# A change to a kernel

A Trainium2 kernel in raw Bass. Each change is traced through the code before it is run; then its result is given, and at the end why.

## The inputs

From the reference program:

~~~python
D_MODEL = 1024
BATCH = 1
SEQ = 512
DEPTH = 1
DEC_BATCH = 8
DEC_SEQ = 1
PAST_LEN = 512
PAGE_SIZE = 128
HEAD_DIM = 64
HEADS_PER_GROUP = 4
DIL_GROUPS = ((128, 1), (512, 4), (2048, 16))
N_ATT_GROUPS = len(DIL_GROUPS)
ATT_WIDTH = N_ATT_GROUPS * HEADS_PER_GROUP * HEAD_DIM
ATT_OUT = HEADS_PER_GROUP * HEAD_DIM
QBLOCK = 128
POOL_WINDOWS = (2, 4, 8, 16)
N_POOL_GROUPS = len(POOL_WINDOWS)
POOL_WIDTH = D_MODEL // 2
POOL_GROUP = POOL_WIDTH // N_POOL_GROUPS
POOL_BUF = max(POOL_WINDOWS) - 1
SSM_WIDTH = D_MODEL // 2
SSM_GROUP_CH = 16
SSM_GROUPS = SSM_WIDTH // SSM_GROUP_CH
SSM_STATE = 64
N_BRANCH = 3
IN_COLS = 3 * ATT_WIDTH + POOL_WIDTH + SSM_WIDTH + N_BRANCH * D_MODEL
SPLIT_POINTS = (ATT_WIDTH, 2 * ATT_WIDTH, 3 * ATT_WIDTH,
                3 * ATT_WIDTH + POOL_WIDTH, 3 * ATT_WIDTH + POOL_WIDTH + SSM_WIDTH)
D_FF = ((8 * D_MODEL + 3 * 256 - 1) // (3 * 256)) * 256
ALPHA = (2 * DEPTH) ** 0.25
BETA = (8 * DEPTH) ** -0.25
LN_EPS = 1e-5
~~~

The reference program's inputs, by name, type and shape:

~~~text
x_prompt: float32 [1, 512, 1024]
x_sample: float32 [8, 1, 1024]
cache_k_w128: float32 [1, 8, 128, 4, 64]
cache_v_w128: float32 [1, 8, 128, 4, 64]
cache_k_w512: float32 [1, 8, 512, 4, 64]
cache_v_w512: float32 [1, 8, 512, 4, 64]
cache_k_w2048: float32 [1, 8, 512, 4, 64]
cache_v_w2048: float32 [1, 8, 512, 4, 64]
state_pool: float32 [1, 8, 15, 512]
state_ssm_re: float32 [1, 8, 32, 64]
state_ssm_im: float32 [1, 8, 32, 64]
w_in: float32 [1, 1024, 6400]
pool_w: float32 [1, 4, 128, 128]
pool_scale: float32 [1, 512]
ssm_lambda_re: float32 [1, 32, 64]
ssm_lambda_im: float32 [1, 32, 64]
ssm_b_re: float32 [1, 32, 64, 16]
ssm_b_im: float32 [1, 32, 64, 16]
ssm_c_re: float32 [1, 32, 16, 64]
ssm_c_im: float32 [1, 32, 16, 64]
ssm_d: float32 [1, 512]
ssm_log_step: float32 [1, 32]
ssm_w_glu: float32 [1, 512, 512]
w_br_att: float32 [1, 256, 1024]
w_br_pool: float32 [1, 512, 1024]
w_br_ssm: float32 [1, 512, 1024]
w_out: float32 [1, 1024, 1024]
ln1_g: float32 [1, 1024]
ln1_b: float32 [1, 1024]
ffn_w_gate: float32 [1, 1024, 2816]
ffn_w_up: float32 [1, 1024, 2816]
ffn_w_down: float32 [1, 2816, 1024]
ln2_g: float32 [1, 1024]
ln2_b: float32 [1, 1024]
~~~

## The kernel

This version passes the check below. Parts that the changes do not touch are left out, as marked.

~~~python
import math
from contextlib import ExitStack
import numpy as np
import concourse.bass as bass
from concourse import mybir
F32 = mybir.dt.float32
F32R = mybir.dt.float32r
I32 = mybir.dt.int32
ALU = mybir.AluOpType
ACT = mybir.ActivationFunctionType
AX = mybir.AxisListType
P = 128
D = 1024
SEQ, DEC = 512, 8
T = SEQ + DEC
# ... lines 16 to 22 left out
DILATION = (1, 4, 16)
PAST = 512
BACK = 128
POOL_W = (2, 4, 8, 16)
PBUF = 15
COL_K, COL_V, COL_POOL, COL_SSM, COL_GATE = 768, 1536, 2304, 2816, 3328
NT = SEQ // P
CH = 8
NC = SEQ // CH
ALPHA = 2.0 ** 0.25
EPS = 1e-5
BIG = 1e30
ROUND = 1.5 * 2.0 ** 23
SLOPE = [[2.0 ** (-8.0 * (4 * g + h + 1) / 12) for h in range(HEADS)] for g in range(N_GROUPS)]
PAN_SSM, PAN_POOL, PAN_POOLG, PAN_POOLB, PAN_QKV = 0, 4, 8, 16, 24
PAN_GLU, PAN_SSMBR, PAN_ATTG, PAN_ATTB, PAN_OUT = 42, 46, 62, 70, 72
PAN_FF, PAN_DOWN, PAN_END = 80, 124, 156
OUT_ATTB, OUT_OUT = PAN_ATTB, PAN_ATTB + 8
READ_FF = (OUT_OUT + 4) // 2
DOWN_K = (6, 6, 5, 5)
RAW, RING = 2, 4
POOL_ADDS = (1, 3)
SP_LAG = 8
LOOK = 3
def panel_blocks(p):
    if PAN_POOLB <= p < PAN_QKV or PAN_GLU <= p < PAN_SSMBR:
        return 4
    if PAN_SSMBR <= p < PAN_ATTG:
        return 8 if p % 2 == 0 else 4
    if p >= PAN_DOWN:
        return DOWN_K[(p - PAN_DOWN) % 4]
    return 8
def qkv_panel(p):
    n = p - PAN_QKV
# ... lines 57 to 66 stand in the diff
ATT_STEPS = [(h, i) for h in range(HEADS) for i in reversed(range(NT))]
def keys_of(g, i):
    return [kt for kt in range(NT) if kt <= i and (g or kt >= i - 1)]
def quads_of(n):
    blocks = [(g, kt) for g in range(N_GROUPS) for kt in keys_of(g, ATT_STEPS[n][1])]
    return [blocks[m:m + 4] for m in range(0, len(blocks), 4)]
def inner_steps():
    out = {}
    slots = [(p, k) for p in range(PAN_QKV + 9, PAN_ATTB) for k in range(panel_blocks(p))]
    where = 0
    for hc in range(2):
        if hc:
            where = slots.index((PAN_GLU, 0))
        parts = [[("v_tokens", hc, i)] for i in range(NT)] + [[("k_tokens", hc, i)] for i in range(NT)]
        steps = range(8 * hc, 8 * hc + 8)
        for n in list(steps) + [None]:
            before = None if n == steps[0] else (steps[-1] if n is None else n - 1)
            lead = [] if before is None else [("normalise", before)]
            if n is not None:
                parts += [lead + [("scores", n, 0)], [("scores", n, 1)], [("scores", n, 2)], []]
                lead = [("exp", n)]
            if before is not None:
                m = len(quads_of(before))
                if n is None:
                    parts += [lead + [("probs", before, 0)]]
                    lead = []
                else:
                    parts += [[("probs", before, 0)]]
                parts += [[("probs", before, j)] for j in range(1, m)] + [lead + [("probs", before, m)]]
# ... lines 96 to 100 left out
        assert slots[where - 1] < (PAN_GLU, 0) or hc and slots[where - 1] < (PAN_DEC, 0)
    out[PAN_DEC, 0], out[PAN_DEC, 3], out[PAN_DEC + 1, 0] = [("decode_rep", 0)], [("decode_rep", 1)], [("decode_rep", 2)]
    out[PAN_DEC + 1, 3] = [("decode_own", 0)]
    at = slots.index((PAN_DEC + 2, 0))
# ... lines 105 to 112 left out
def build(nc, ins, outs):
# ... lines 114 to 122 left out
    with ctx:
        ctx.enter_context(nc.allow_non_contiguous_dma(reason="per-feature vectors: one element per partition"))
        place = [((nc.sbuf_base + 31) // 32) * 32]
        def at(name, shape, dt, offset=None):
            size = 4 * int(np.prod(shape[1:]))
            where = place[0] if offset is None else offset
            if offset is None:
                place[0] += (size + 31) // 32 * 32
            return nc.alloc_sbuf_tensor_at(name, shape, dt, offset=where)
        def region(size):
            where = place[0]
            place[0] += (size + 31) // 32 * 32
            return where
        raw = at("raw", [P, RAW, 1024], F32)
        w_hi = at("w_hi", [P, RING, 1024], F32R)
        w_lo = at("w_lo", [P, RING, 1024], F32R)
        r_xhi, r_xlo = region(4 * KD * T), region(4 * KD * T)
        x_hi = at("x_hi", [P, KD, T], F32R, r_xhi)
        x_lo = at("x_lo", [P, KD, T], F32R, r_xlo)
        r_z = region(4 * KD * T)
        z = at("z", [P, KD, T], F32, r_z)
        tg = at("tg", [P, 2, T], F32)
        tw = at("tw", [P, 2, T], F32)
        ident = at("ident", [P, P], F32)
        ones = at("ones", [P, P], F32)
# ... lines 148 to 154 stand in the diff
        small = at("small", [P, 64], F32)
        pt32 = at("pt32", [P, 3, 32], F32, r_dec + 2560)
        diag32 = at("diag32", [32, 3, 32], F32, r_dec + 2944)
        s32 = at("s32", [P, 3, 32], F32, r_dec + 3328)
        stage_dec = at("stage_dec", [32, 512], F32)
        ln1g, ln1b, ln2g, ln2b = (vecs[:, 8 * n:8 * n + 8] for n in range(4))
        pscale, dskip = vecs[:, 32:36], vecs[:, 36:40]
        dexp = at("dexp", [P, 3, 2, 3, 32], F32, r_dec + 3712)
        hfin = at("hfin", [P, 2, 36], F32)
        rotk = at("rotk", [P, 6, 2, 16], F32)
# ... lines 165 to 172 stand in the diff
        bp = at("bp", [P, 2, 4, CH, 32], F32, r1)
        bt = [at(f"bt{n}", [P, 4, 2, P], F32, r1 + 8192 + 4096 * n) for n in range(2)]
        cp = [at(f"cp{m}", [P, CH + 1, 2, 4, 32], F32, (r1 + 16384, r3)[m]) for m in range(2)]
        kbd = [at(f"kbd{m}", [P, CH, P], F32, (r1 + 25600, r3 + 9216)[m]) for m in range(2)]
        bpc = tg[:, :, :].rearrange("p a b -> p (a b)")[:, 0:CH * P].rearrange("p (k n q c) -> p k n q c", k=CH, n=2, q=4)
        cpc = at("cpc", [P, CH + 1, 2, 4, 16], F32, r_dec)
        t1 = at("t1", [P, 1024], F32, r1 + 29696)
# ... lines 180 to 188 stand in the diff
        dec0 = [at("dec00", [P, 4, NC], F32, r4 + 10752), dec01]
        vsb = at("vsb", [P, 4, 2 * 72], F32, r4 + 11776)
        wrot = at("wrot", [P, 2, 4, NC], F32, r4 + 14080)
        grot = at("grot", [P, 2, 4, NC], F32, r4 + 16128)
        hst = at("hst", [P, 2, 4, 73], F32, r4 + 18176)
        st_out = at("st_out", [36, 2, P], F32, r4 + 20512)
        bbar = at("bbar", [P, 2, 16, 16], F32, r_y)
        cc = at("cc", [P, 2, 16, 16], F32, r_y + 2048)
        h0 = at("h0", [P, 2, DEC, 16], F32, r_y + 4096)
        par = at("par", [P, 34, 16], F32, r_y + 5120)
        braw = at("braw", [P, 2, 16, 16], F32, r1 + 16384)
        craw = at("craw", [P, 2, 4, 2, E], F32, r1 + 18432)
        h0raw = at("h0raw", [P, 2, P], F32, r1 + 22528)
        lrow = at("lrow", [16, 3, P], F32, r1 + 23552)
        srow = at("srow", [16, 2], F32, r1 + 25088)
        u_ssm = at("u_ssm", [P, 4, T], F32, r_u)
        yp_hi = at("yp_hi", [P, 4, T], F32R, r2)
        yp_lo = at("yp_lo", [P, 4, T], F32R, r2 + 8320)
        ys_hi = at("ys_hi", [P, 4, T], F32R, r3)
        ys_lo = at("ys_lo", [P, 4, T], F32R, r3 + 8320)
        q_t = at("q_t", [P, 2, 3, T], F32, r1)
        k_t = at("k_t", [P, 2, 3, T], F32, r1 + 12480)
        v_t = at("v_t", [P, 3, T], F32, r1 + 24960)
        reps = [at("qrep", [32, 3, 256], F32, r1 + 31232), at("krep", [32, 3, 256], F32, r4 + 16384),
                at("vrep", [32, 3, 256], F32, r4 + 19456)]
        v_tok = at("v_tok", [P, NT, 3, 256], F32, r2)
        k_tok = at("k_tok", [P, NT, 3, P], F32, r2 + 12288)
        ya_hi = at("ya_hi", [P, 2, T], F32R, r_y)
        ya_lo = at("ya_lo", [P, 2, T], F32R, r_y + 4160)
        cbuf = [at(f"cbuf{n}", [P, DEC, 256], F32, b) for n, b in enumerate((r1, r1 + 8192, r1 + 16384, r4, r4 + 8192))]
        cbuf.append(cbuf[0])
        tga = at("tga", [P, KD, T], F32, r2)
        td = at("td", [P, 3, 512], F32, r4 + 14336)
        sc = at("sc", [P, 2, 1280], F32, r4)
        ptr = at("ptr", [P, 2, 512], F32, r4 + 10240)
        tdi = at("tdi", [P, 512], I32, r4)
        m_hi = at("m_hi", [P, KD, T], F32R, r1)
        m_lo = at("m_lo", [P, KD, T], F32R, r1 + 16640)
        assert r1 + 33280 <= r2
        f_hi = at("f_hi", [P, KF, T], F32R, r1)
        f_lo = at("f_lo", [P, KF, T], F32R, r1 + 45760)
        (L_SHIFT, L_ACC, L_ACCQ, L_SQ, L_RSTD, L_OFF, L_MEAN) = (0, 1, 2, 3, 5, 6, 7)
        lnr = at("lnr", [P, 8, T], F32, r2)
        ztok = at("ztok", [P, NT, D], F32, r_xhi)
        zdec = at("zdec", [DEC, D], F32, r_xlo)
        gb = at("gb", [P, 2, D], F32, r1 + 91520)
# ... lines 235 to 241 stand in the diff
        def rows(a):
            return a.rearrange("p (h t) -> p h t", h=2)
        sems = {}
        def sem(name):
            if name not in sems:
                sems[name] = ctx.enter_context(nc.semaphore(name))
            return sems[name]
        raw_full = [sem(f"raw_full{n}") for n in range(RAW)]
        hi_done, lo_done = sem("hi_done"), sem("lo_done")
        panel_done = sem("panel_done")
        drained = [sem(f"drained{n}") for n in range(4)]
        x_in, par_in, vec_in = sem("x_in"), sem("par_in"), sem("vec_in")
        consts = sem("consts")
        def w_view(w):
            return w[0].rearrange("(k p) n -> p k n", p=P)
        v_in, v_out, v_glu = w_view(w_in), w_view(w_out), w_view(w_glu)
        v_bra, v_brp, v_brs = w_view(w_br_att), w_view(w_br_pool), w_view(w_br_ssm)
        v_gate, v_up, v_down = w_view(w_gate), w_view(w_up), w_view(w_down)
# ... lines 260 to 284 left out
        def _(sp):
            def load(p, slot, src, blocks, wait, rows_of=None):
                if wait is not None:
                    sp.wait_ge(lo_done, wait)
                dst = raw[:, slot, 0:blocks * P].rearrange("p (k n) -> p k n", k=rows_of or blocks)
                sp.dma_start(dst, src).then_inc(raw_full[slot], 16)
            sent = {}
            def store(dst, src, name):
                sent[name] = sent.get(name, 0) + 16
                sp.dma_start(dst, src).then_inc(sem(name), 16)
# ... lines 295 to 297 left out
                (lrow[:, 0, :], lam_re[0].rearrange("(a g) p -> a (g p)", g=2)),
                (lrow[:, 1, :], lam_im[0].rearrange("(a g) p -> a (g p)", g=2)),
                (srow[:, :], log_step[0].rearrange("(a g) -> a g", g=2)),
            ]
            for n, (b, c, h) in enumerate(((b_re, c_re, ssm_re), (b_im, c_im, ssm_im))):
                loads.append((braw[:, n, :, :], b[0].rearrange("(a g) p h -> (g p) a h", g=2)))
                for m in range(2):
                    loads.append((craw[:, n, :, m, :], c[0].rearrange("(t g) h p -> (g h) t p", t=4)))
                loads.append((h0raw[:, n, :], h[0].rearrange("b (a g) p -> (b a) (g p)", g=2)))
            for dst, src in loads:
                sp.dma_start(dst, src).then_inc(par_in, 16)
            assert len(loads) == N_PAR
            loads = [(spool[:, :], state_pool[0].rearrange("b r c -> (b r) c")),
                     (poolw[:, :, :], pool_w[0].rearrange("g c e -> c g e")),
                     (dskip, ssm_d[0].rearrange("(k p) -> p k", p=P)),
                     (pscale, pool_scale[0].rearrange("(k p) -> p k", p=P))]
            for n, vec in enumerate((ln1_g, ln1_b, ln2_g, ln2_b)):
                loads.append((vecs[:, 8 * n:8 * n + 8], vec[0].rearrange("(k p) -> p k", p=P)))
            for dst, src in loads:
# ... lines 317 to 323 stand in the diff
                        sp.dma_start(ust[ct][32 * a:32 * a + 32, q, :, 0:NC],
                                     u_ssm[r, ct, 0:SEQ].rearrange("p (j s c) -> p j s c", j=2, s=4)[:, :, 3 - a, :]
                                     ).then_inc(sem(f"stacked{ct}"), 16)
                    sp.dma_start(ust[ct][0:32, q, 1, NC:], u_ssm[r, ct, SEQ:T]).then_inc(sem(f"stacked{ct}"), 16)
            def cache_load(n):
                g, cache = n % 3, (cache_k, cache_v)[n // 3]
                keys, step = (P, DILATION[g]) if g < 2 else (PAST // DILATION[2], DILATION[2])
                src = cache[g][0].rearrange("b (r s) h e -> r s b (h e)", s=step)[:, 0]
                sp.dma_start(cbuf[n][0:keys, :, :], src).then_inc(sem(f"cache_in{n}"), 16)
            for p in range(RAW, PAN_OUT):
                load(p, p % RAW, panel_source(p), panel_blocks(p), p - RAW + 1, 2 if p >= PAN_ATTB else None)
                for step in AFTER.get(p - SP_LAG, []) + [x for k in range(8) for x in INNER.get((p - SP_LAG, k), [])]:
                    if step[0] == "ssm_out":
                        ct = step[1]
                        sp.wait_ge(sem("state_staged"), ct + 1)
                        for n, (prompt, sample) in enumerate(((ssmre_p, ssmre_s), (ssmim_p, ssmim_s))):
                            store(prompt[0, 0].rearrange("(a g) p -> a (g p)", g=2)[4 * ct:4 * ct + 4], st_out[0:4, n, :],
                                  f"state_sent{ct}")
                            store(sample[0].rearrange("b (a g) p -> b a (g p)", g=2)[:, 4 * ct:4 * ct + 4],
                                  st_out[4:36, n, :], f"state_sent{ct}")
                    if step == "pool_old":
                        sp.wait_ge(sem("pool_staged"), 1)
                        store(pool_p[0, 0], stage_dec[0:PBUF, :], "pool_sent")
                        store(pool_s[0].rearrange("b s c -> (b s) c"), stage_dec[PBUF:PBUF + DEC, :], "pool_sent")
                    if step[0] in ("v_tokens", "k_tokens"):
                        name, hc, i = step
                        sp.wait_ge(sem(name), NT * hc + i + 1)
                        c = slice(P * hc, P * hc + P)
                        for g in range(N_GROUPS):
                            if g or i == NT - 1:
                                dst = (vp, kp)[name == "k_tokens"][g][0, 0].rearrange("t h e -> t (h e)")
                                t0 = 0 if g == 0 else P * i
                                store(dst[t0:t0 + P, c], k_tok[:, i, g, :] if name == "k_tokens" else v_tok[:, i, g, c],
                                      f"{name}_sent{hc}")
                if p == 10:
                    sp.wait_ge(drained[0], 2)
                    sp.wait_ge(drained[1], 2)
# ... lines 361 to 369 stand in the diff
                    for n in range(5):
                        cache_load(n)
                if p == PAN_DEC + 8:
                    sp.wait_ge(sem("reps_done"), 3)
                    for g in range(N_GROUPS):
                        store(ks[g][0].rearrange("b s h e -> b (s h e)"), reps[1][0:32:4, g, :], "reps_sent")
                        store(vs[g][0].rearrange("b s h e -> b (s h e)"), reps[2][0:32:4, g, :], "reps_sent")
                if p == PAN_DEC + 10:
                    sp.wait_ge(sem("cache_scored"), 1)
                    cache_load(5)
            with sp.Fori(0, KD // 2) as i:
                for j in range(2):
                    load(None, j, v_out[:, :, bass.ds(i * (2 * P) + P * j, P)], 8, i * 2 + (PAN_OUT + j - RAW + 1))
            sp.wait_ge(sem("decode_done"), 1)
            sp.wait_ge(sem("reps_sent"), 16 * 2 * N_GROUPS)
            for n, vec in enumerate((ln2_g, ln2_b)):
                sp.dma_start(gb[:, n, :], vec[0].unsqueeze(0).broadcast_to([P, D])).then_inc(sem("gb_in"), 16)
            with sp.Fori(0, KF) as i:
                for j, view in enumerate((v_gate, v_up)):
                    load(None, j, view[:, :, bass.ds(i * P, P)], 8, i * 2 + (PAN_FF + j - RAW + 1))
            with sp.Fori(0, KD) as i:
                k0 = 0
                for j, blocks in enumerate(DOWN_K):
                    load(None, j % 2, v_down[:, k0:k0 + blocks, bass.ds(i * P, P)], blocks, i * 4 + (PAN_DOWN + j - RAW + 1))
                    k0 += blocks
            for i in range(NT + 1):
                if i in POOL_ADDS:
                    sp.wait_ge(sem("y_added_pool"), POOL_ADDS.index(i) + 1)
                else:
                    sp.wait_ge(sem("y_added"), len([n for n in range(i + 1) if n not in POOL_ADDS]))
# ... lines 400 to 403 left out
            for name, value in sent.items():
                sp.wait_ge(sem(name), value)
        @block.gpsimd
        def _(pool):
# ... lines 408 to 422 left out
            for g, w in enumerate(POOL_W):
                link(nc.gpsimd.affine_select(out=wsel[:, g, :], in_=ones[:, 0:DEC], compare_op=ALU.is_ge, fill=0.0,
                                             base=-(PBUF - w + 1), pattern=[[-PBUF, DEC]], channel_multiplier=1))
                link(nc.gpsimd.affine_select(out=wsel[:, g, :], in_=wsel[:, g, :], compare_op=ALU.is_ge, fill=0.0,
                                             base=PBUF - 1, pattern=[[PBUF, DEC]], channel_multiplier=-1))
# ... lines 428 to 464 left out
            for n, t in enumerate(POOL_ADDS):
# ... lines 466 to 468 left out
        def _(pe):
# ... lines 470 to 473 left out
            def multiply(slot, blocks, hi, lo, out_pair, k0=0, first=True, last=True, inner=None,
                         ready=None, middle=None):
                for k in range(blocks):
# ... lines 477 to 479 left out
                    for m, (w, x) in enumerate(((wh, hi), (wh, lo), (wl, hi))):
# ... lines 481 to 504 left out
            for c in range(KD):
                ins = tr(ps[:, 0, DEC * c:DEC * c + DEC], xstok[0:DEC, P * c:P * c + P])
# ... lines 507 to 521 left out
            def ssm_prep(ct):
                m = ct % 2
                pe.wait_ge(sem("spread"), ct + 1)
                if ct == 0:
                    pe.wait_ge(sem("par_read"), 3)
                    pe.wait_ge(sem("psum_old_read"), 1)
                    pe.wait_ge(sem("pool_staged"), 1)
                else:
                    pe.wait_ge(sem("v_copied"), ct)
                    pe.wait_ge(sem("k_copied"), ct)
                if ct == 2:
                    pe.wait_ge(sem("pool_scaled"), 4)
                if ct >= 2:
                    pe.wait_ge(sem("y_read"), ct - 1)
                    pe.wait_ge(sem("state_staged"), ct - 1)
                for n in range(2):
                    for k in range(CH):
                        q, half = k // 2, k % 2
                        ins = tr(ps[:, 4 + 2 * n + q // 2, P * (k % 4):P * (k % 4) + P],
                                 bp[:, n, q, 4 * half:4 * half + 4, :].rearrange("p k c -> p (k c)"))
                ins.then_inc(sem("bt_turned"), 1)
                pe.wait_ge(sem("bt_copied"), ct + 1)
                for q in range(4):
                    for n in range(2):
                        ins = mm(ps[32 * q:32 * q + 32, 4, 0:256], bp[:, n, q, 0, :], cp[m][:, 0:CH, n, q, :],
                                 start=n == 0, stop=n == 1)
                ins.then_inc(sem("k_formed"), 1)
            def ssm_in(ct):
                pe.wait_ge(sem(f"stacked{ct}"), 16 * 20)
                for q in range(4):
                    for n in range(2):
                        c = 144 * (q % 2) + 72 * n
                        mm(ps[:, 6 + q // 2, c:c + 72], bt[n][:, q, 0, :], ust[ct][:, q, 1, :],
                           start=True, stop=False, skip_group_check=True)
                        ins = mm(ps[:, 6 + q // 2, c:c + NC], bt[n][:, q, 1, :], ust[ct][:, q, 0, 0:NC],
                                 start=False, stop=True, skip_group_check=True)
                ins.then_inc(sem("v_formed"), 1)
            def ssm_out(ct):
# ... lines 560 to 569 left out
                for j in range(CH):
                    mm(ps[:, 4, NC * j:512], kbd[m][:, j, :], u_ssm[:, ct, 0:NC * (CH - j)],
                       start=j == 0, stop=False, skip_group_check=True)
                for t in range(CH):
                    for n in range(2):
                        for q in range(4):
                            r = slice(32 * q, 32 * q + 32)
                            mm(ps[r, 4, NC * t:NC * t + NC], cp[m][:, t + 1, n, q, :], hst[:, n, q, 0:NC],
                               start=False, stop=n == 1, skip_group_check=True)
                for q in range(4):
                    for n in range(2):
                        ins = mm(ps[32 * q:32 * q + 32, 5, 0:DEC], cp[m][:, 0, n, q, :], hst[:, n, q, 65:73],
# ... lines 582 to 586 left out
            def pool_old():
# ... lines 588 to 592 left out
                for g in range(4):
                    ins = mm(ps[:, 4, DEC * g:DEC * g + DEC], spool[0:120, P * g:P * g + P], wsel[0:120, g, :],
                             start=True, stop=True)
                ins.then_inc(sem("psum_old"), 1)
                for g in range(4):
                    ins = tr(ps[0:PBUF + DEC, 5, P * g:P * g + P], upool[:, g, 16 + SEQ - PBUF:16 + T])
                ins.then_inc(sem("pool_turned"), 1)
            def pool_mix():
# ... lines 601 to 612 left out
            def v_tokens(hc, i):
# ... lines 614 to 623 left out
            def k_tokens(hc, i):
                pe.wait_ge(sem("v_tokens"), NT * hc + i + 1)
# ... lines 626 to 665 left out
            def decode_out():
# ... lines 667 to 673 left out
                for g in range(N_GROUPS):
                    keys = P if g < 2 else 32
                    pe.wait_ge(sem(f"cache_in{3 + g}"), 16)
                    for hc in range(2):
                        for b in range(DEC):
# ... lines 679 to 682 left out
            def scores(n, g):
                h, i = ATT_STEPS[n]
                r = slice(64 * (h % 2), 64 * (h % 2) + 64)
                if n % 8 == 0 and g == 0:
                    pe.wait_ge(sem("k_tokens"), NT * (n // 8 + 1))
# ... lines 688 to 693 left out
            def probs(n, m):
# ... lines 695 to 702 left out
                if m < len(quads):
                    for j, _ in enumerate(quads[m]):
# ... lines 705 to 707 left out
                if m >= 1:
                    if m == 1 and n >= 1:
                        pe.wait_ge(sem("o_split"), n)
                    for j, (g, kt) in enumerate(quads[m - 1]):
# ... lines 712 to 715 left out
            todo = {"turn_params": turn_params, "ssm_prep": ssm_prep, "ssm_in": ssm_in, "ssm_out": ssm_out,
                    "pool_old": pool_old, "pool_mix": pool_mix, "v_tokens": v_tokens, "k_tokens": k_tokens,
                    "scores": scores, "probs": probs, "decode_rep": decode_rep, "decode_spread": decode_spread,
                    "decode_scores": lambda _: decode_scores(), "decode_softmax": lambda _: decode_softmax(),
                    "decode_out": lambda _: decode_out()}
            def run(step):
                name, args = (step[0], step[1:]) if isinstance(step, tuple) else (step, ())
                if name in todo:
                    todo[name](*args)
# ... lines 725 to 743 left out
            for p in range(PAN_ATTB, PAN_OUT):
                pe.wait_ge(lo_done, p + 1)
                for o in range(4):
                    n = OUT_ATTB + 4 * (p - PAN_ATTB) + o
                    pe.wait_ge(drained[n % 2], n // 2)
                    for k in range(2):
                        wh, wl = (w[:, p % RING, 512 * k + P * o:512 * k + P * o + P] for w in (w_hi, w_lo))
                        for m, (w, x) in enumerate(((wh, ya_hi), (wh, ya_lo), (wl, ya_hi))):
# ... lines 752 to 789 left out
            def turn(o, read, free):
# ... lines 791 to 794 left out
                tr(ps[0:DEC, 5 + 2 * o, 0:P], tw[:, o, SEQ:T]).then_inc(sem("z_turned"), 1)
            def down_turn(i, first):
                for o in range(2):
                    k0 = 0
                    for j, blocks in enumerate(DOWN_K):
# ... lines 800 to 813 left out
        def _(act):
# ... lines 815 to 831 left out
            A(x_hi[:, :, SEQ:T], ps[:, 0, 0:DEC * KD].rearrange("p (c b) -> p c b", b=DEC), ACT.Copy).then_inc(sem("x_high"), 1)
# ... lines 833 to 835 left out
            def params():
# ... lines 837 to 839 left out
            def evacuate(p):
# ... lines 841 to 861 left out
                elif p >= PAN_SSMBR:
                    if p % 2 == 0:
                        if p in (PAN_SSMBR, PAN_SSMBR + 2):
                            act.wait_ge(sem("glu_used"), 4)
                        else:
                            act.wait_ge(drained[1], (p - 3) // 2 + 1)
                        A(rows(tg[:, (p - PAN_SSMBR) // 2 % 2, :]), pair(0), ACT.Tanh, scale=0.5).then_inc(drained[0], 1)
                elif p < PAN_GLU:
                    kind, g, hc = qkv_panel(p)
                    if p == PAN_QKV:
                        act.wait_ge(sem("y_formed"), 4)
                    if kind == 2 and hc == 1 and g == 0:
                        act.wait_ge(sem("v_turned"), NT)
                        act.wait_ge(sem("decode_kept"), 3)
                    dst = (q_t[:, hc, g, :], k_t[:, hc, g, :], v_t[:, g, :])[kind]
                    A(rows(dst), pair(p % 2), ACT.Copy).then_inc(drained[p % 2], 1)
                else:
                    n = p - PAN_GLU
# ... lines 880 to 886 stand in the diff
                if ct >= 2:
                    act.wait_ge(sem("y_formed"), ct - 1)
                for g in range(2):
                    r = slice(64 * g, 64 * g + 64)
                    A(bp[r].rearrange("p n q k c -> p (n q) k c")[:, :, :, 16 * g:16 * g + 16],
                      bpc[r].rearrange("p k n q c -> p (n q) k c"), ACT.Copy)
# ... lines 893 to 898 stand in the diff
                        ins = A(bt[n][:, 2 * half:2 * half + 2, :, :].rearrange("p q k c -> p (q k c)"),
                                ps[:, 4 + 2 * n + half, :], ACT.Copy)
                ins.then_inc(sem("bt_copied"), 1)
            def ssm_in(ct):
                act.wait_ge(sem("v_formed"), ct + 1)
                if ct >= 1:
                    act.wait_ge(sem("h_done"), ct)
                A(vsb[:, :, :].rearrange("p (b q) c -> p b (q c)", b=2), ps[:, 6:8, 0:288], ACT.Copy).then_inc(sem("v_copied"), 1)
            def ssm_out(ct):
                act.wait_ge(sem("state_turned"), ct + 1)
                if ct >= 1:
                    act.wait_ge(sem(f"state_sent{ct - 1}"), 64)
                A(st_out[:, :, :], ps[0:36, 6, 0:256].rearrange("p (n c) -> p n c", n=2), ACT.Copy).then_inc(sem("state_staged"), 1)
            def gelu(ct):
                act.wait_ge(sem("g_in"), ct + 1)
                A(t2_row, t1_row, ACT.Tanh, scale=math.sqrt(2 / math.pi)).then_inc(sem("g_tanh"), 1)
            def high_rows(dst, ct, scale):
                A(dst[:, ct, 0:SEQ].rearrange("p (c s) -> p c s", s=CH),
# ... lines 917 to 923 left out
            def pool_old():
                act.wait_ge(sem("pool_turned"), 1)
                A(stage_dec[0:PBUF + DEC, :], ps[0:PBUF + DEC, 5, :], ACT.Copy).then_inc(sem("pool_staged"), 1)
            def pool_mix():
# ... lines 928 to 930 left out
            def v_tokens(hc, i):
                act.wait_ge(sem("v_turned"), NT * hc + i + 1)
                A(v_tok[:, i, :, P * hc:P * hc + P], ps[:, 4 + i, 0:384].rearrange("p (g c) -> p g c", g=3),
                  ACT.Copy).then_inc(sem("v_tokens"), 1)
            def k_tokens(hc, i):
# ... lines 936 to 939 left out
                A(k_tok[:, i, g0:3, :], ps[:, 4 + i, P * g0:384].rearrange("p (g c) -> p g c", c=P),
                  ACT.Copy).then_inc(sem("k_tokens"), 1)
# ... lines 942 to 959 left out
            def exp(n):
                act.wait_ge(sem("max_done"), n + 1)
                cols = P * sum(len(quad) for quad in quads_of(n))
                A(sc[:, n % 2, 0:cols], sc[:, n % 2, 0:cols], ACT.Exp, bias=small[:, 8 + n % 2:9 + n % 2], scale=0.125,
                  accum_out=small[:, 10 + n % 2:11 + n % 2]).then_inc(sem("exp_done"), 1)
            def probs(n, m):
                h, i = ATT_STEPS[n]
                quads = quads_of(n)
                turned = sum(len(quads_of(j)) for j in range(n)) + m
                if m < len(quads):
                    k = len(quads[m])
                    act.wait_ge(sem("pt_turned"), turned + 1)
                    if turned >= 2:
                        act.wait_ge(sem("pt_used"), turned - 1)
                    A(ptr[:, turned % 2, 0:P * k], ps[:, 7, 0:P * k], ACT.Copy).then_inc(sem("pt_copied"), 1)
                else:
                    act.wait_ge(sem("pt_used"), turned)
                    r = slice(64 * (h % 2), 64 * (h % 2) + 64)
# ... lines 978 to 985 stand in the diff
                name, args = (step[0], step[1:]) if isinstance(step, tuple) else (step, ())
                if name in todo:
                    todo[name](*args)
            for step in AFTER[-1]:
                run(step)
            for p in range(PAN_OUT):
                hi_static(p + LOOK)
                for k in range(panel_blocks(p)):
                    for step in INNER.get((p, k), []):
                        run(step)
                evacuate(p)
                if p >= PAN_ATTB:
                    for n in range(4 * (p - PAN_ATTB), 4 * (p - PAN_ATTB) + 4):
                        act.wait_ge(sem("m_summed"), n + 1)
                        A(m_hi[:, n, :], z[:, n, :], ACT.Copy, scale=0.5).then_inc(sem("m_high"), 1)
                for step in AFTER.get(p, []):
                    run(step)
                if p == PAN_SSMBR - 1:
# ... lines 1004 to 1051 left out
            def to_rows(o, output):
# ... lines 1053 to 1055 left out
                A(zdec[:, c], ps[0:DEC, 5 + 2 * o, 0:P], ACT.Copy).then_inc(drained[2 + o], 1)
# ... lines 1057 to 1075 left out
            for t in range(NT + 1):
                row, n = (ztok[:, t, :], P) if t < NT else (zdec[:, :], DEC)
                A(row, row, ACT.Identity, bias=rn[0:n, 1, t:t + 1], scale=rn[0:n, 0, t:t + 1]).then_inc(sem("y_normed"), 1)
        @block.vector
        def _(dve):
# ... lines 1081 to 1087 left out
            def tell(ins, name):
                told[name] = told.get(name, 0) + 1
                ins.then_inc(sem(name), 1)
                dve.wait_ge(sem(name), told[name])
# ... lines 1092 to 1102 left out
            tell(V.tensor_tensor(x_lo[:, :, SEQ:T], ps[:, 0, 0:DEC * KD].rearrange("p (c b) -> p c b", b=DEC),
# ... lines 1104 to 1112 left out
            def turn_params():
# ... lines 1114 to 1126 left out
                tell(V.tensor_copy(h0[:, :, :, :], ps[:, 7, 0:256].rearrange("p (n b a) -> p n b a", n=2, b=DEC)), "par_read")
# ... lines 1128 to 1131 left out
            def params():
# ... lines 1133 to 1138 left out
                def exp(out, a):
# ... lines 1140 to 1149 left out
                exp(ST, ST)
                tt(MAG, LR, ST, ALU.mult)
                exp(MAG, MAG)
# ... lines 1153 to 1172 left out
                tt(TMP2, LI, LI, ALU.mult)
                tt(TMP, TMP, TMP2, ALU.add)
                link(V.reciprocal(v(TMP), v(TMP)))
                tt(CFR, CFR, TMP, ALU.mult)
                tt(CFI, CFI, TMP, ALU.mult)
                for a, b in ((LBR, L2R), (L2R, L4R), (L4R, L8R)):
                    cmul_par(b, a, a, False)
                for a, b in ((MAG, A8), (A8, A8), (A8, A8)):
                    tt(b, a, a, ALU.mult)
                link(V.tensor_copy(v(PR), v(COS)))
                link(V.tensor_copy(v(PI), v(SIN)))
                for _ in range(3):
                    unit_square()
                cf = [v(n).unsqueeze(1).unsqueeze(3).broadcast_to([P, 2, 16, 16]) for n in (CFR, CFI)]
                w1, w2 = (x[:, 0:512].rearrange("p (n a h) -> p n a h", n=2, a=16) for x in (t1, t2))
                cmul(bbar[:, 0, :, :], bbar[:, 1, :, :], braw[:, :, :, :], cf[0], cf[1], False, w1, w2, lambda x, n: x[:, n])
                for m in range(2):
                    V.memset(kbd[m][:, :, :], 0.0)
# ... lines 1191 to 1196 stand in the diff
                    link(V.tensor_tensor(v(out), v(a), v(b), op))
                both = par[:, PR:PR + 2, :]
                V.tensor_tensor(par[:, TMP:TMP + 2, :], both, both, ALU.mult)
                tt(TMP3, PR, PI, ALU.mult)
                V.tensor_tensor(v(PR), v(TMP), v(TMP2), ALU.subtract)
                link(V.tensor_scalar(v(PI), v(TMP3), 2.0, None, ALU.mult))
                link(V.tensor_tensor(par[:, TMP:TMP + 2, :], both, both, ALU.mult))
                tt(TMP, TMP, TMP2, ALU.add)
                link(V.tensor_scalar(v(TMP), v(TMP), -0.5, 1.5, ALU.mult, ALU.add))
                link(V.tensor_tensor(both, both, v(TMP).unsqueeze(1).broadcast_to([P, 2, 16]), ALU.mult))
            def powers(ct):
                aq = slice(4 * ct, 4 * ct + 4)
                if ct == 0:
                    for k in range(6):
                        link(V.tensor_copy(rotk[:, k, :, :], par[:, PR:PR + 2, :]))
                        if k < 5:
                            unit_square()
                else:
# ... lines 1215 to 1236 left out
                link(V.tensor_copy(dec0[ct % 2][:, :, :], v(A8)[:, aq].unsqueeze(2).broadcast_to([P, 4, NC])))
                tell(V.memset(dec0[ct % 2][:, :, 0:1], 0.0), "powers_done")
            def ssm_prep(ct):
                dve.wait_ge(sem("k_formed"), ct + 1)
                for q in range(4):
                    r = slice(32 * q, 32 * q + 32)
                    ins = V.tensor_copy(kbd[ct % 2][r, :, 32 * q:32 * q + 32],
                                        ps[r, 4, 0:256].rearrange("p (j c) -> p j c", j=CH))
                    if q < 3:
                        link(ins)
                    else:
                        tell(ins, "k_copied")
            def scan(ct):
# ... lines 1250 to 1253 left out
                w1, w2 = (x[:, 0:8 * NC].rearrange("p (n q c) -> p n q c", n=2, q=4) for x in (t1, t2))
                e_r, e_i = (ein[ct % 2][:, n, :, :].unsqueeze(1).broadcast_to([P, 2, 4, NC]) for n in range(2))
# ... lines 1256 to 1258 left out
                cmul(wrot[:, 0], wrot[:, 1], both[:, :, :, 0:NC], e_r, e_i, True, w1, w2, part)
# ... lines 1260 to 1264 left out
                for n in range(2):
                    L = (LBR, LBI)[n]
                    d = (t1, t2)[n][:, 0:64].rearrange("p (n b q) -> p n b q", n=2, q=4)
                    ins = V.tensor_tensor(d, h0[:, :, :, aq],
                                          par[:, L, aq].unsqueeze(1).unsqueeze(1).broadcast_to([P, 2, DEC, 4]), ALU.mult)
# ... lines 1270 to 1276 left out
            def ssm_out(ct):
# ... lines 1278 to 1280 left out
                tell(V.scalar_tensor_tensor(u_ssm[:, ct, SEQ:T], u_ssm[:, ct, SEQ:T], dskip[:, ct:ct + 1],
                                            ps[:, 5, 0:DEC], ALU.mult, ALU.add), "y_read")
            def gelu(ct):
# ... lines 1284 to 1300 left out
            def pool_old():
# ... lines 1302 to 1311 left out
                tell(V.memset(ust[1][:, :, 1, NC:], 0.0), "stack_zeros")
            def pool_diff():
                dve.wait_ge(sem("pool_turned"), 1)
                for g, w in enumerate(POOL_W):
                    src = upool[:, g, 0:16 + SEQ]
                    n, size = 1, SEQ + 16
                    bufs = wide
                    cur, turn = src, 0
                    while n < w:
                        out = bufs[turn]
                        link(V.tensor_tensor(out[:, 2 * n - 1:size], cur[:, 2 * n - 1:size], cur[:, n - 1:size - n], ALU.add))
                        cur, turn, n = out, 1 - turn, 2 * n
                    tot = cur[:, 16:16 + SEQ]
                    link(V.tensor_tensor(small[:, 16:32], tot[:, 0:16], rcnt[:, g, :], ALU.mult))
                    link(V.tensor_tensor(oldsum[:, g, :], oldsum[:, g, :], upool[:, g, 16 + SEQ:16 + T], ALU.add))
                    link(V.scalar_tensor_tensor(upool[:, g, 16 + SEQ:16 + T], oldsum[:, g, :], 1.0 / w,
                                                upool[:, g, 16 + SEQ:16 + T], ALU.mult, ALU.subtract))
                    link(V.scalar_tensor_tensor(upool[:, g, 32:16 + SEQ], tot[:, 16:SEQ], 1.0 / w,
                                                upool[:, g, 32:16 + SEQ], ALU.mult, ALU.subtract))
                    tell(V.tensor_tensor(upool[:, g, 16:32], small[:, 16:32], upool[:, g, 16:32], ALU.subtract), "diff_done")
            def pool_mix():
                for g in range(4):
                    dve.wait_ge(sem("pool_mixed"), g + 1)
                    tell(V.tensor_scalar(rows(tw[:, g % 2, :]), pair(2 + g % 2), pscale[:, g:g + 1], None, ALU.mult),
# ... lines 1336 to 1342 stand in the diff
                dve.wait_ge(sem("v_turned"), NT * (hc + 1))
                for n, src in enumerate((q_t[:, hc, :, SEQ:T], k_t[:, hc, :, SEQ:T], v_t[:, :, SEQ:T])):
                    tell(V.tensor_copy(dexp[:, n, hc, :, :].rearrange("p g (b h) -> p g b h", h=4),
                                       src.unsqueeze(3).broadcast_to([P, 3, DEC, 4])), "decode_kept")
            def decode_consts():
                rep = ident[0:32, 0:32].rearrange("p (b h) -> p h b", h=4)
                link(V.tensor_reduce(small[0:32, 4:8], rep, AX.X, ALU.add))
                link(V.tensor_copy(hmask[:, :, :], small[0:32, 4:8].unsqueeze(2).broadcast_to([32, 4, E])))
                for g in range(N_GROUPS):
                    for h in range(HEADS):
                        link(V.memset(small[0:32, 32 + 4 * g + h:33 + 4 * g + h], -8.0 * SLOPE[g][h]))
                for g in range(N_GROUPS):
                    link(V.tensor_tensor(small[0:32, 12:16], small[0:32, 4:8], small[0:32, 32 + 4 * g:36 + 4 * g], ALU.mult))
                    link(V.tensor_reduce(small[0:32, 44 + g:45 + g], small[0:32, 12:16], AX.X, ALU.add))
            def decode_own(_):
                dve.wait_ge(sem("reps_done"), 3)
                for g in range(N_GROUPS):
                    w1 = tw[0:32, 0, 0:256]
# ... lines 1361 to 1429 left out
            def probs(n, m):
# ... lines 1431 to 1476 left out
            todo = {"turn_params": turn_params, "params": params, "powers": powers, "ssm_prep": ssm_prep, "scan": scan,
                    "ssm_out": ssm_out, "gelu": gelu, "gelu_split": gelu_split, "pool_old": pool_old,
                    "pool_diff": pool_diff, "pool_mix": pool_mix, "v_tokens": v_tokens, "decode_consts": decode_consts,
                    "decode_own": decode_own, "decode_spread": decode_spread, "decode_scores": lambda _: decode_scores(),
                    "decode_softmax": lambda _: decode_softmax(), "decode_out": lambda _: decode_out(), "bias": bias,
                    "scores": scores, "normalise": normalise, "probs": probs}
            def run(step):
                name, args = (step[0], step[1:]) if isinstance(step, tuple) else (step, ())
                if name in todo:
                    todo[name](*args)
# ... lines 1487 to 1571 left out
            def statistics(o, output, read):
                dve.wait_ge(drained[2 + o], read)
                for t in range(NT + 1):
                    row, n = (ztok[:, t, :], P) if t < NT else (zdec[:, :], DEC)
# ... lines 1576 to 1592 left out
            for t in range(NT + 1):
                n = P if t < NT else DEC
# ... lines 1595 to 1600 left out
            for t in range(NT + 1):
                row, n = (ztok[:, t, :], P) if t < NT else (zdec[:, :], DEC)
# ... lines 1603 to 1613 left out
_OUTS = ([(1, SEQ, D), (DEC, 1, D)] + [(1, 1, min(w, SEQ), HEADS, E) for w in WINDOWS for _ in range(2)]
         + [(1, 1, PBUF, 512), (1, 1, 32, 64), (1, 1, 32, 64)] + [(1, DEC, 1, HEADS, E)] * 6
         + [(1, DEC, 1, 512), (1, DEC, 32, 64), (1, DEC, 32, 64)])
def kernel(**inputs):
# ... lines 1618 to 1622 left out
    for name in _INS:
        a = _np.ascontiguousarray(inputs[name])
        arrays[f"in_{name}"] = a
        ins.append(nc.dram_tensor(f"in_{name}", a.shape, F32, kind="ExternalInput").ap())
    for n, shape in enumerate(_OUTS):
        outs.append(nc.dram_tensor(f"out_{n}", shape, F32, kind="ExternalOutput").ap())
# ... lines 1629 to 1631 left out
~~~

## The check

Each version is built for the chip and then run in the instruction-level simulator with its race detector on. The run must end, and the outputs must be finite and agree with the reference within bounds. A version can fail by a data race, a semaphore race, a deadlock, NaN or inf, wrong values, a read of memory that it has not written, or a refusal by the build. The simulator fills memory that was never written with NaN and refuses most reads of bytes that still belong to an earlier tile.

## Change 1, to the kernel above

~~~diff
--- before.py
+++ after.py
@@ -57,10 +57,11 @@
     return (n % 9) // 3, n % 3, n // 9
 AFTER = {
     -1: ["turn_params", "params", ("powers", 0)],
-    9: ["pool_old", ("powers", 1), ("ssm_prep", 0)], 10: [("ssm_in", 0), ("scan", 0)], 11: ["pool_diff"],
-    12: [("ssm_prep", 1), ("powers", 2)], 13: [("ssm_in", 1), ("ssm_out", 0)], 14: ["pool_mix"], 15: [("scan", 1)],
-    16: [("ssm_prep", 2), ("powers", 3)], 17: [("ssm_in", 2), ("ssm_out", 1)], 18: [("scan", 2)],
-    19: [("ssm_prep", 3)], 20: [("ssm_in", 3), ("ssm_out", 2)], 21: [("scan", 3)], 23: [("ssm_out", 3)],
+    9: ["pool_old", ("expand", 0), ("powers", 1)], 10: [("ssm_prep", 0)],
+    11: [("ssm_in", 0), ("expand", 1), ("scan", 0), "pool_diff"],
+    12: [("ssm_prep", 1), ("powers", 2)], 13: [("ssm_in", 1), ("ssm_out", 0), ("expand", 2)], 14: ["pool_mix"],
+    15: [("scan", 1), ("ssm_prep", 2), ("powers", 3)], 16: [("ssm_in", 2)], 17: [("ssm_out", 1), ("expand", 3)],
+    18: [("scan", 2)], 19: [("ssm_prep", 3)], 20: [("ssm_in", 3), ("ssm_out", 2)], 21: [("scan", 3)], 22: [("ssm_out", 3)],
     24: [("gelu", 0)], 25: [("gelu", 1)], 26: [("gelu", 2)], 27: [("gelu", 3)], 28: ["gelu_split"], 29: ["bias"],
     53: ["decode_consts"],
 }
@@ -148,7 +149,7 @@
         vecs = at("vecs", [P, 48], F32)
         rcnt = at("rcnt", [P, 4, 16], F32)
         wsel = at("wsel", [P, 4, DEC], F32)
-        r_dec = region(6144)
+        r_dec = region(6016)
         hmask = at("hmask", [32, 4, E], F32, r_dec)
         sc32 = at("sc32", [32, 3 * P], F32, r_dec + 1024)
         dist32 = at("dist32", [32, 3 * P], F32)
@@ -165,8 +166,8 @@
         oldsum = at("oldsum", [P, 4, DEC], F32)
         ein1 = at("ein1", [P, 2, 4, NC], F32)
         dec01 = at("dec01", [P, 4, NC], F32)
-        r1, r2, r3 = region(36 * 1024), region(18432), region(16640)
-        r_u, r_y, r4 = region(8320), region(8320), region(22784)
+        r1, r2, r3 = region(36096), region(18432), region(16640)
+        r_u, r_y, r4 = region(8320), region(8320), region(23840)
         assert place[0] <= nc.sbuf_usable_end, place[0]
         xtok = at("xtok", [P, NT, D], F32, r2)
         xstok = at("xstok", [DEC, D], F32, r3)
@@ -180,9 +181,8 @@
         t2 = tw[:, :, :].rearrange("p a b -> p (a b)")
         wide = [a[:, 0:SEQ + 16] for a in (t1, t2)]
         spool = at("spool", [120, 512], F32, r1 + 33792)
-        ust23 = at("ust23", [P, 2, 4, 2, NC + DEC], F32, r4)
-        ust = [at(f"ust{ct}", [P, 4, 2, NC + DEC], F32, b) for ct, b in enumerate((r2, r1 + 33792))] + [
-            ust23[:, ct, :, :, :] for ct in range(2)]
+        ust = [at(f"ust{ct}", [P, 4, 2, NC + DEC], F32, b) for ct, b in enumerate((r2, r1 + 33792, r4 + 21536))]
+        ust.append(ust[1])
         poolw = at("poolw", [P, 4, P], F32, r3 + 13312)
         upool = at("upool", [P, 4, 16 + T], F32, r4)
         ein = [at("ein0", [P, 2, 4, NC], F32, r4 + 8704), ein1]
@@ -235,7 +235,7 @@
         stats = at("stats", [P, NT + 1, KD, 6], F32, r1 + 91520 + 8192)
         mv = at("mv", [P, NT + 1, 2], F32, r1 + 91520 + 8192 + 960)
         rn = at("rn", [P, 2, NT + 1], F32, r1 + 91520 + 8192 + 1024)
-        assert r1 + 91520 + 9280 <= r4 + 22784
+        assert r1 + 91520 + 9280 <= r4 + 23840
         ps = ctx.enter_context(nc.psum_tensor("ps", [P, 8, 512], F32))
         def pair(n):
             return ps[:, 2 * n:2 * n + 2, 0:HALF]
@@ -317,7 +317,10 @@
                 sp.dma_start(dst, src).then_inc(vec_in, 16)
             assert len(loads) == N_VEC
             def stack(ct):
-                sp.wait_ge(sem("stack_zeros"), min(ct, 2) + 1)
+                if ct < 3:
+                    sp.wait_ge(sem("stack_zeros"), (1, 3, 2)[ct])
+                else:
+                    sp.wait_ge(sem("v_formed"), 2)
                 for q in range(4):
                     r = slice(32 * q, 32 * q + 32)
                     for a in range(4):
@@ -361,9 +364,9 @@
                     stack(0)
                 if p == 12:
                     stack(1)
-                if p == 17:
+                if p == 14:
                     stack(2)
-                if p == 20:
+                if p == 18:
                     stack(3)
                 if p == PAN_DEC + 6:
                     sp.wait_ge(sem("o_split"), len(ATT_STEPS))
@@ -880,7 +883,7 @@
                     if n >= 2:
                         act.wait_ge(sem("glu_used"), n - 1)
                     A(rows(tg[:, n % 2, :]), pair(p % 2), ACT.Tanh, scale=0.5).then_inc(drained[p % 2], 1)
-            def ssm_prep(ct):
+            def expand(ct):
                 act.wait_ge(sem("powers_done"), ct + 1)
                 if ct >= 1:
                     act.wait_ge(sem("k_formed"), ct)
@@ -893,6 +896,7 @@
                     ins = A(cp[ct % 2][r].rearrange("p k n q c -> p (k n q) c")[:, :, 16 * g:16 * g + 16],
                             cpc[r].rearrange("p k n q c -> p (k n q) c"), ACT.Copy)
                 ins.then_inc(sem("spread"), 1)
+            def ssm_prep(ct):
                 act.wait_ge(sem("bt_turned"), ct + 1)
                 for n in range(2):
                     for half in range(2):
@@ -978,8 +982,8 @@
                     A(ya_hi[r, h // 2, P * i:P * i + P], ps[r, 6, 0:P], ACT.Copy).then_inc(sem("o_high"), 1)
             t1_row = tw[:, 0, :]
             t2_row = tw[:, 1, :]
-            todo = {"ssm_prep": ssm_prep, "ssm_in": ssm_in, "ssm_out": ssm_out, "v_tokens": v_tokens, "k_tokens": k_tokens,
-                    "exp": exp, "probs": probs, "gelu": gelu, "params": params, "pool_old": pool_old, "pool_mix": pool_mix,
+            todo = {"expand": expand, "ssm_prep": ssm_prep, "ssm_in": ssm_in, "ssm_out": ssm_out,
+                    "v_tokens": v_tokens, "k_tokens": k_tokens, "exp": exp, "probs": probs, "gelu": gelu, "params": params, "pool_old": pool_old, "pool_mix": pool_mix,
                     "gelu_split": gelu_split, "decode_rep": decode_rep, "decode_softmax": lambda _: decode_softmax(),
                     "decode_out": lambda _: decode_out()}
             def run(step):
@@ -1191,6 +1195,7 @@
                     V.memset(cp[m][:, :, :, :, :], 0.0)
                 V.memset(bp[:, :, :, :, :], 0.0)
                 tell(V.memset(ust[0][:, :, 1, NC:], 0.0), "stack_zeros")
+                tell(V.memset(ust[2][:, :, 1, NC:], 0.0), "stack_zeros")
                 link(V.memset(hst[:, :, :, 0:1], 0.0))
             def unit_square():
                 def tt(out, a, b, op):
@@ -1336,7 +1341,6 @@
                          "pool_scaled")
                     dve.wait_ge(sem("pool_high"), g + 1)
                     tell(V.tensor_tensor(yp_lo[:, g, :], tw[:, g % 2, :], yp_hi[:, g, :].bitcast(F32), ALU.subtract), "pool_split")
-                tell(V.memset(ust23[:, :, :, 1, NC:], 0.0), "stack_zeros")
             def v_tokens(hc, i):
                 if i < NT - 1:
                     return
~~~

### Trace

1. Hunks in order.
- AFTER: ACT's old `ssm_prep` becomes `expand` plus `ssm_prep`. `ssm_prep` 0 and 2, `ssm_in` 0 and 2, `scan` 0, and `powers` 3 move. `("ssm_out", 3)` goes from key 23 to key 22.
- `r_dec` 6144 to 6016.
- `r1` 36864 to 36096, `r4` 22784 to 23840.
- `ust23` is gone. `ust[2]` sits at r4+21536, and `ust[3]` is `ust[1]`.
- The tail assert follows r4.
- `stack` waits change: stack_zeros 1, 3, 2, and v_formed 2 for ct 3.
- `stack(2)` moves to p 14, `stack(3)` to p 18.
- ACT `expand` is split off, ending at `spread`. `ssm_prep` starts at `bt_turned`.
- ACT `todo` gains `expand`.
- DVE `params` clears `ust[2]`. The `ust23` memset after `pool_mix` goes.

2. Do the shrunken regions still hold their tenants? In r_dec, `dexp` begins at 3712 and takes 3·2·3·32·4 = 2304, ending at 6016 exactly. `cpc` takes 9·2·4·16·4 = 4608. In r1, `ust[1]` begins at 33792 and takes 4·2·72·4 = 2304, ending at 36096 exactly; `spool` ends at 35840 and `qrep` at 34304. In r4, `st_out` ends at 20512+1024 = 21536, and `ust[2]` ends at 23840. All fit. r4 − r1 is now 87808, so the tail assert reads 100800 <= 111648.

3. Total space: raw and both rings 40960, x and z 49920, tg and tw 8320, ident and ones 1024, vecs/rcnt/wsel 576, r_dec 6016, dist32 1536, small 256, stage_dec 2048, hfin 288, rotk 768, oldsum 128, ein1 2048, dec01 1024, regions 111648. The sum is 226560, which is 160 above the passing 226400. The Trainium skill's SBUF page gives 229376 active bytes per partition and about 208 KiB after the DMA scratch. The passing version already exceeds the latter, so this kernel's `sbuf_usable_end` is not that figure. Its value and `sbuf_base` are not printed. A refusal is possible but nothing printed shows one.

4. Do the stack_zeros counts name the right buffers? DVE tells in the order `ust[0]` (1), `ust[2]` (2), both in `params`, then `ust[1]` in `pool_old` (3). The tuple `(1, 3, 2)[ct]` gives ct 0→1, ct 1→3, ct 2→2. Correct. For ct 3, the zeros in partitions 32 to 127 of `[:, :, 1, NC:]` were set by `pool_old`, and the stacking DMAs write only `ust[ct][0:32, q, 1, NC:]` there, so they survive. Everything else that `ssm_in` reads is rewritten by 4·(4+1) = 20 DMAs, matching `16 * 20`.

5. Can `stack(3)` overwrite `ust[1]` while PE reads it? It waits for `v_formed` at 2, raised by the last matmul of `ssm_in(1)`. Matmuls complete in program order according to the skill's TensorE page, so the reads are over. That `ssm_in(1)` runs after panel 13, and panels through 18 are already requested when SP waits at p 18. No circle there.

6. Does the split lose an order? ACT `expand(ct)` keeps `powers_done`, `k_formed` and `y_formed`. PE `ssm_prep` still waits `spread`, and ACT's bt copies still wait `bt_turned`. `expand(2)` at 13 needs `powers(2)` (12), `k_formed` 2 (12) and `y_formed` 1 (13): all are earlier on their queues, and PE needs nothing later from ACT to reach them. `expand(3)` at 17 needs `powers(3)` (15), `k_formed` 3 (15) and `y_formed` 2 (17). The waits inside `powers` are left out.

7. Per-engine order of the other steps. PE: pool_old, prep0, in0, prep1, in1, out0, mix, prep2, in2, out1, prep3, in3, out2, out3, the same as before. DVE: pool_old, powers1, prep0, scan0, diff, prep1, powers2, out0, mix, scan1, prep2, powers3, out1, scan2, prep3, out2, scan3, out3, also the same. On ACT only `expand(2)` jumps ahead of `pool_mix`. So buffers within the sequence keep their order; what changes is their place among the panels.

8. Which waits tie these steps to panel flow? ACT `ssm_out(ct)` does `act.wait_ge(sem(f"state_sent{ct - 1}"), 64)`. Those 64 come from SP, four stores of 16, in `AFTER.get(p - SP_LAG, [])` with `SP_LAG = 8`, and only after `load(p, ...)` has been issued with the wait `p - RAW + 1` on `lo_done`, that is p − 1. So if `ssm_out(ct-1)` stands at key b, SP must pass load b+8, needing `lo_done` at b+7, so panels 0 to b+6 must be split. On the other side, ACT runs `hi_static(p + LOOK)` at the top of each p with `LOOK = 3`, then `evacuate(p)`, then the AFTER steps. At key a it has issued high parts through panel a+3.

9. Numbers. ct 1: b = 13, a = 17: SP at p 21 needs panels through 19; ACT has reached 20. Good. ct 2: b = 17, a = 20: SP at p 25 needs `lo_done` 24, panels through 23; ACT has reached exactly 23. Good. ct 3 before the change: b = 20, a = 23: SP at p 28 needs `lo_done` 27, panels through 26; ACT has reached 26. Good with nothing spare.

10. ct 3 now: b = 20, a = 22. SP at p 28 still needs `lo_done` 27, so panel 26 must be split. ACT, standing in AFTER[22], has run `hi_static` only through 25. Panel 26's high part is issued at p 23, behind the blocked wait. The low part is the remainder after the high part, so `lo_done` stops at 26.

11. Could something break the circle? ACT waits for state_sent2; SP holds those stores behind `load(28)`; that load waits for panel 26's low part, which waits for ACT's panel 26. Storing earlier is impossible, since the step loop follows `load` in the same iteration. ACT's queue is strict FIFO. Panel 26 uses slot 26 % 4 = 2, held by panel 22 until PE finishes it, but the call for its high part comes only at p 23. The body of `hi_static` is left out; the printed call gives ACT the panel at p + 3, and the exact fit of the two earlier cases agrees with that.

12. Weighing: layout, zero counts, reuse of `ust[1]` and the `expand` waits close. The shift of `ssm_out(3)` by one panel closes a cycle on every schedule: ACT on state_sent2, SP on `lo_done` 27, the split on ACT. The space assert is a smaller uncertainty. The forecast is a deadlock around panel 22.

Verdict before the run: it deadlocks (chance of passing: 8 in 100).

### Result

The version deadlocked.

~~~text
DeadlockException: Deadlock detected!
simulate(): machine quiescent with 18 timeline(s) still parked — deadlock:
  core 0 I-2611: parked on SemWait { wait: SyncWait { sync_type: semaphore, id: 103, ant_name: Some("lo_done"), wait_mode: sem_ge_imm, wait_value: Some(27), wait_reg: None }, receive_overhead_ns: 12 }
  core 0 I-321: parked on SemWait { wait: SyncWait { sync_type: semaphore, id: 103, ant_name: Some("lo_done"), wait_mode: sem_ge_imm, wait_value: Some(27), wait_reg: None }, receive_overhead_ns: 0 }
  core 0 I-6703: parked on SemWait { wait: SyncWait { sync_type: semaphore, id: 124, ant_name: Some("state_sent2"), wait_mode: sem_ge_imm, wait_value: Some(64), wait_reg: None }, receive_overhead_ns: 8 }
  core 0 I-682: parked on SemWait { wait: SyncWait { sync_type: semaphore, id: 102, ant_name: Some("hi_done"), wait_mode: sem_ge_imm, wait_value: Some(27), wait_reg: None }, receive_overhead_ns: 35 }
[cut]
~~~

## Trying a fix

Steps 10 and 11 found it: ACT, in `("ssm_out", 3)` at key 22, parks on `state_sent2` at 64, SP parks on `lo_done` at 27, and a `hi_done` wait at 27 shows panel 26 unsplit. A repair must issue that high part first; key 23 does.

~~~diff
--- before.py
+++ after.py
@@ -62,5 +62,5 @@
     12: [("ssm_prep", 1), ("powers", 2)], 13: [("ssm_in", 1), ("ssm_out", 0), ("expand", 2)], 14: ["pool_mix"],
     15: [("scan", 1), ("ssm_prep", 2), ("powers", 3)], 16: [("ssm_in", 2)], 17: [("ssm_out", 1), ("expand", 3)],
-    18: [("scan", 2)], 19: [("ssm_prep", 3)], 20: [("ssm_in", 3), ("ssm_out", 2)], 21: [("scan", 3)], 22: [("ssm_out", 3)],
+    18: [("scan", 2)], 19: [("ssm_prep", 3)], 20: [("ssm_in", 3), ("ssm_out", 2)], 21: [("scan", 3)], 23: [("ssm_out", 3)],
     24: [("gelu", 0)], 25: [("gelu", 1)], 26: [("gelu", 2)], 27: [("gelu", 3)], 28: ["gelu_split"], 29: ["bias"],
     53: ["decode_consts"],
~~~

At key 23 ACT has already called `hi_static(26)`, so `lo_done` can reach 27, SP can pass `load(28)` and send the four stores. The earlier pairs 13/17 and 17/20 keep their distances, and no count or space total moves. The remaining risk is a fault this deadlock hid: an order lost by the new place of `ust[2]`, the reuse of `ust[1]` or the earlier `expand(3)`, whose left-out neighbours cannot be checked. Passing is the likelier outcome. Chance of passing: 88 in 100.

The patched version passed the check.

The run confirms that key 23 cures the wait cycle in the simulator; the patched version was not run on a chip. No order is added. The change gives up running `("ssm_out", 3)` one panel earlier. "A repair must issue that high part first" is too strong: with `SP_LAG = 7` the stores would follow `load(27)`, which needs panels only through 25. `stack`, `expand` and the layout passed together; no run tested them singly.

## Why change 1 failed

The rule follows from the waits in SP's `load` and from ACT's call `hi_static(p + LOOK)`: with the stored step at key b and the waiting step at key a, b + `SP_LAG` − 2 must not exceed a + `LOOK`. Before the change, key 23 met it with equality. A chip would hang too: the Trainium skill's page on debugging hangs names an unsatisfiable set of semaphore waits as a cause (not run there).

The trace in hindsight. Steps 8 to 10 decided it, and their numbers hold, as do the space sum of 226560 and the growth of 160. Step 11 rested on the left-out body of `hi_static`; its "Storing earlier is impossible" holds only with `SP_LAG` kept at 8. Step 6 left the waits inside `powers` open, and the patched version passing answers that for the simulator. Step 3's space doubt is settled, since the version was built and reached the simulator.

To carry over. When a step that waits for a store's completion is moved to an earlier panel, or the step that feeds the store to a later one, recompute whether the queue issuing that store can reach it: the panels that the preceding loads need must not exceed the waiting engine's own look-ahead at its place, where that engine issues their high parts.
